# Paired-head value products, double-buffered attention weights and an eighth page slot in the second half of the value-page stream

A Trainium2 kernel in raw Bass, reviewed for correctness before it was run.

## The reference

~~~python
import jax, jax.numpy as jnp
from jax import lax
import numpy as np
D_MODEL = 1024
BATCH = 1
SEQ = 512
DEPTH = 2
DEC_BATCH = 8
DEC_SEQ = 1
PAST_LEN = 2048
PAGE_SIZE = 128
N_A = DEPTH // 2
N_B = DEPTH - N_A
PLE_DIM = 256
EPS = 1e-6
GLA_HEADS = 4
GLA_DK = D_MODEL // 2
GLA_DV = D_MODEL
GLA_HK = GLA_DK // GLA_HEADS
GLA_HV = GLA_DV // GLA_HEADS
GATE_RANK = 16
GATE_NORM = 16.0
CHUNK = 64
GLA_IN = 2 * GLA_DK + 2 * GLA_DV + GATE_RANK
SB_HEADS = 16
SB_HD = D_MODEL // SB_HEADS
SB_WIDTH = SB_HEADS * SB_HD
Q_BLOCK = 128
SB_BIAS_INIT = -8.0
kernel_name = 'yoco_gla_stickbreaking_step'
def rms_norm(x, g):
    xf = x.astype(jnp.float32)
    y = xf * lax.rsqrt(jnp.mean(xf * xf, axis=-1, keepdims=True) + EPS)
    return (y * g.astype(jnp.float32)).astype(x.dtype)
def gla_chunked(q, k, v, gk, s0):
    B, L, H, DK = q.shape
    DV = v.shape[-1]
    c = min(CHUNK, L)
    n = -(-L // c)
    pad = n * c - L
    def prep(a):
        a = jnp.pad(a.astype(jnp.float32), ((0, 0), (0, pad), (0, 0), (0, 0)))
        return a.reshape(B, n, c, H, a.shape[-1]).transpose(0, 3, 1, 2, 4)
    qc, kc, vc, gc = prep(q), prep(k), prep(v), prep(gk)
    b = jnp.cumsum(gc, axis=3)
    b_last = b[:, :, :, -1:, :]
    q_in = qc * jnp.exp(b)
    k_in = kc * jnp.exp(-b)
    causal = jnp.tril(jnp.ones((c, c), dtype=bool))
    att = jnp.where(causal, jnp.einsum('bhnik,bhnjk->bhnij', q_in, k_in), 0.0)
    o_intra = jnp.einsum('bhnij,bhnjv->bhniv', att, vc)
    chunk_kv = jnp.einsum('bhnck,bhncv->bhnkv', kc * jnp.exp(b_last - b), vc)
    decay = jnp.exp(b_last[:, :, :, 0, :])
    if s0 is None:
        s0 = jnp.zeros((B, H, DK, DV), jnp.float32)
    def step(s, inp):
        dcy, kv = inp
        return dcy[..., None] * s + kv, s
    s_final, s_starts = lax.scan(step, s0.astype(jnp.float32),
                                 (jnp.moveaxis(decay, 2, 0), jnp.moveaxis(chunk_kv, 2, 0)))
    s_starts = jnp.moveaxis(s_starts, 0, 2)
    o_inter = jnp.einsum('bhnck,bhnkv->bhncv', q_in, s_starts)
    o = (o_intra + o_inter).transpose(0, 2, 3, 1, 4).reshape(B, n * c, H, DV)[:, :L]
    return o, s_final
def gla_mixer(hn, w_in, w_gk2, b_gk, g_out, w_out, s0):
    B, L, _ = hn.shape
    proj = hn @ w_in
    i1, i2 = GLA_DK, 2 * GLA_DK
    i3, i4 = i2 + GLA_DV, i2 + 2 * GLA_DV
    q = proj[..., :i1].reshape(B, L, GLA_HEADS, GLA_HK) * (GLA_HK ** -0.5)
    k = proj[..., i1:i2].reshape(B, L, GLA_HEADS, GLA_HK)
    v = proj[..., i2:i3].reshape(B, L, GLA_HEADS, GLA_HV)
    g = proj[..., i3:i4]
    gk = jax.nn.log_sigmoid((proj[..., i4:] @ w_gk2 + b_gk).astype(jnp.float32)) / GATE_NORM
    gk = gk.reshape(B, L, GLA_HEADS, GLA_HK)
    o, s = gla_chunked(q, k, v, gk, s0)
    o = rms_norm(o, g_out).astype(hn.dtype).reshape(B, L, GLA_DV) * jax.nn.silu(g)
    return o @ w_out, s
def stick_breaking(q, k, v, bias, q_pos, k_pos):
    B, Lq, H, D = q.shape
    qb = min(Q_BLOCK, Lq)
    nb = -(-Lq // qb)
    pad = nb * qb - Lq
    qblocks = jnp.pad(q, ((0, 0), (0, pad), (0, 0), (0, 0))).reshape(B, nb, qb, H, D).transpose(1, 0, 2, 3, 4)
    pblocks = jnp.pad(q_pos, (0, pad)).reshape(nb, qb)
    scale = D ** -0.5
    bias_f = bias.astype(jnp.float32)[None, :, None, None]
    def one_block(args):
        qblk, pos = args
        z = jnp.einsum('bqhd,bkhd->bhqk', qblk, k).astype(jnp.float32) * scale + bias_f
        mask = k_pos[None, :] < pos[:, None]
        log_keep = jnp.where(mask, jax.nn.log_sigmoid(-z), 0.0)
        later = lax.cumsum(log_keep, axis=3, reverse=True) - log_keep
        a = jnp.where(mask, jnp.exp(jax.nn.log_sigmoid(z) + later), 0.0)
        return jnp.einsum('bhqk,bkhd->bqhd', a.astype(v.dtype), v)
    out = lax.map(one_block, (qblocks, pblocks))
    return out.transpose(1, 0, 2, 3, 4).reshape(B, nb * qb, H, D)[:, :Lq]
def sb_mixer(hn, w_in, bias, w_out, k_all, v_all, q_pos, k_pos):
    B, L, _ = hn.shape
    proj = hn @ w_in
    q = proj[..., :SB_WIDTH].reshape(B, L, SB_HEADS, SB_HD)
    g = proj[..., SB_WIDTH:]
    o = stick_breaking(q, k_all, v_all, bias, q_pos, k_pos).reshape(B, L, SB_WIDTH) * jax.nn.silu(g)
    return o @ w_out
def shared_kv(h, g_kv, w_kv):
    B, L, _ = h.shape
    kv = rms_norm(h, g_kv) @ w_kv
    k = kv[..., :SB_WIDTH].reshape(B, L, SB_HEADS, SB_HD)
    v = kv[..., SB_WIDTH:].reshape(B, L, SB_HEADS, SB_HD)
    return k, v
def ple_add(h, p_i, g, w_gate, w_up):
    gate = jax.nn.sigmoid(rms_norm(h, g) @ w_gate)
    return h + gate * (p_i @ w_up)
def run_group(x, p, gla_s0, k_past, v_past, g_pre, w_ple_gate, w_ple_up, g_ple,
              gla_w_in, gla_w_gk2, gla_b_gk, gla_g_out, gla_w_out,
              g_kv, w_kv, sb_w_in, sb_bias, sb_w_out, g_final):
    L = x.shape[1]
    past = 0 if k_past is None else k_past.shape[1]
    q_pos = past + jnp.arange(L, dtype=jnp.int32)
    k_pos = jnp.arange(past + L, dtype=jnp.int32)
    h = x
    states = []
    k_new = v_new = k_all = v_all = None
    for i in range(DEPTH):
        hn = rms_norm(h, g_pre[i])
        if i < N_A:
            s0 = None if gla_s0 is None else gla_s0[i]
            out, s = gla_mixer(hn, gla_w_in[i], gla_w_gk2[i], gla_b_gk[i], gla_g_out[i], gla_w_out[i], s0)
            states.append(s.astype(x.dtype))
        else:
            j = i - N_A
            out = sb_mixer(hn, sb_w_in[j], sb_bias[j], sb_w_out[j], k_all, v_all, q_pos, k_pos)
        h = h + out
        h = ple_add(h, p[i], g_ple[i], w_ple_gate[i], w_ple_up[i])
        if i == N_A - 1:
            k_new, v_new = shared_kv(h, g_kv, w_kv)
            if k_past is None:
                k_all, v_all = k_new, v_new
            else:
                k_all = jnp.concatenate([k_past.astype(k_new.dtype), k_new], axis=1)
                v_all = jnp.concatenate([v_past.astype(v_new.dtype), v_new], axis=1)
    return rms_norm(h, g_final), jnp.stack(states), k_new, v_new
def setup_inputs(seed: int = 0) -> dict:
    key = jax.random.key(seed)
    ks = jax.random.split(key, 24)
    n_pages = PAST_LEN // PAGE_SIZE
    n_pool = (DEC_BATCH * n_pages * 5) // 4
    def nrm(k, shape, scale=1.0):
        return jax.random.normal(k, shape, jnp.float32) * scale
    perm = jax.random.permutation(ks[5], n_pool)[:DEC_BATCH * n_pages]
    page_table = perm.reshape(DEC_BATCH, n_pages).astype(jnp.int32)
    return {
        'x_prompt': nrm(ks[0], (BATCH, SEQ, D_MODEL)),
        'x_sample': nrm(ks[1], (DEC_BATCH, DEC_SEQ, D_MODEL)),
        'state_gla': nrm(ks[2], (N_A, DEC_BATCH, GLA_HEADS, GLA_HK, GLA_HV), 0.3),
        'cache_k': nrm(ks[3], (n_pool, PAGE_SIZE, SB_HEADS, SB_HD)),
        'cache_v': nrm(ks[4], (n_pool, PAGE_SIZE, SB_HEADS, SB_HD)),
        'page_table': page_table,
        'p_prompt': nrm(ks[6], (DEPTH, BATCH, SEQ, PLE_DIM)),
        'p_sample': nrm(ks[7], (DEPTH, DEC_BATCH, DEC_SEQ, PLE_DIM)),
        'g_pre': 1.0 + nrm(ks[8], (DEPTH, D_MODEL), 0.05),
        'w_ple_gate': nrm(ks[9], (DEPTH, D_MODEL, D_MODEL), D_MODEL ** -0.5),
        'w_ple_up': nrm(ks[10], (DEPTH, PLE_DIM, D_MODEL), 0.5 * PLE_DIM ** -0.5),
        'g_ple': 1.0 + nrm(ks[11], (DEPTH, D_MODEL), 0.05),
        'gla_w_in': nrm(ks[12], (N_A, D_MODEL, GLA_IN), D_MODEL ** -0.5),
        'gla_w_gk2': nrm(ks[13], (N_A, GATE_RANK, GLA_DK), GATE_RANK ** -0.5),
        'gla_b_gk': nrm(ks[14], (N_A, GLA_DK), 0.1),
        'gla_g_out': 1.0 + nrm(ks[15], (N_A, GLA_HV), 0.05),
        'gla_w_out': nrm(ks[16], (N_A, GLA_DV, D_MODEL), 0.5 * GLA_DV ** -0.5),
        'g_kv': 1.0 + nrm(ks[17], (D_MODEL,), 0.05),
        'w_kv': nrm(ks[18], (D_MODEL, 2 * SB_WIDTH), D_MODEL ** -0.5),
        'sb_w_in': nrm(ks[19], (N_B, D_MODEL, 2 * SB_WIDTH), D_MODEL ** -0.5),
        'sb_bias': SB_BIAS_INIT + nrm(ks[22], (N_B, SB_HEADS), 0.3),
        'sb_w_out': nrm(ks[20], (N_B, SB_WIDTH, D_MODEL), 0.5 * SB_WIDTH ** -0.5),
        'g_final': 1.0 + nrm(ks[21], (D_MODEL,), 0.05),
    }
def reference(x_prompt, x_sample, state_gla, cache_k, cache_v, page_table, p_prompt, p_sample,
              g_pre, w_ple_gate, w_ple_up, g_ple, gla_w_in, gla_w_gk2, gla_b_gk, gla_g_out, gla_w_out,
              g_kv, w_kv, sb_w_in, sb_bias, sb_w_out, g_final):
    weights = (g_pre, w_ple_gate, w_ple_up, g_ple, gla_w_in, gla_w_gk2, gla_b_gk, gla_g_out, gla_w_out,
               g_kv, w_kv, sb_w_in, sb_bias, sb_w_out, g_final)
    y_prompt, state_gla_prompt, k_prompt, v_prompt = run_group(x_prompt, p_prompt, None, None, None, *weights)
    db, n_pages = page_table.shape
    k_past = cache_k[page_table].reshape(db, n_pages * PAGE_SIZE, SB_HEADS, SB_HD)
    v_past = cache_v[page_table].reshape(db, n_pages * PAGE_SIZE, SB_HEADS, SB_HD)
    y_sample, state_gla_sample, k_sample, v_sample = run_group(x_sample, p_sample, state_gla, k_past, v_past, *weights)
    return (y_prompt, y_sample, state_gla_prompt, state_gla_sample, k_prompt, v_prompt, k_sample, v_sample)
_drawn_inputs = setup_inputs
def setup_inputs(seed=0):
    import zlib
    import numpy as np
    out = dict(_drawn_inputs(seed))
    spreads = {}
    factors = {'cache_k': 8.0,
     'cache_v': 7.744,
     'g_ple': 8.0,
     'gla_g_out': 4.168,
     'sb_w_in': 8.0,
     'sb_bias': 8.0,
     'sb_w_out': 7.562}
    for name, (base, spread) in spreads.items():
        noise = np.random.default_rng([zlib.crc32(name.encode()), seed]).standard_normal(out[name].shape)
        drawn = base * np.exp(spread * noise) if base else spread * noise
        out[name] = __import__('jax').numpy.asarray(drawn.astype(out[name].dtype))
    for name, factor in factors.items():
        out[name] = (out[name] * factor).astype(out[name].dtype)
    return out
~~~

## The kernel before

This version passed the check below.

Parts that the change does not touch are left out, as marked.

~~~python
import concourse.bass as bass
from concourse import mybir
from contextlib import ExitStack
F32 = mybir.dt.float32
F32R = mybir.dt.float32r
BF16 = mybir.dt.bfloat16
I32 = mybir.dt.int32
ALU = mybir.AluOpType
ACT = mybir.ActivationFunctionType
AX = mybir.AxisListType
P = 128
D = 1024
KT = D // P
NP_TOK = 512
NS = 8
T = NP_TOK + NS
H2 = T // 2
TB = NP_TOK // P
PLE = 256
EPS = 1e-6
GH, HK, HV = 4, 128, 256
CH = 64
NCH = NP_TOK // CH
RANK = 16
GATE_NORM = 16.0
SH, HD = 16, 64
NPG = 16
PAST = P * NPG
NPAGES = NS * NPG
NEG = -1e30
SW = 32
SV = HV // P
PHASES = {}
# ... lines 34 to 40 left out
NJOBS = _j
WITH_SAMPLES = ("g1", "K", "V", "wo1", "ple1")
UNSPLIT = ("wo0", "ple0", "q1", "g1")
GFINAL, GOUT, BGK, NVEC = 40, 48, 50, 54
X_SETS = ("A", "B", "A", "B", "B", "B", "A")
X_GAIN = (0, GOUT, 16, 8, 32, None, 24)
X_SPLIT = (0, 4, 5, 6)
S_STAGES = (("qk", 8), ("v", 8), ("g", 8), ("wo", 8), ("up", 2), ("ple", 8), ("q1", 8))
S_BLOCKS = [(name, k) for name, n in S_STAGES for k in range(n)]
S_FIRST = {name: sum(n for _, n in S_STAGES[:i]) for i, (name, _) in enumerate(S_STAGES)}
S_DONE = {name: S_FIRST[name] + n for name, n in S_STAGES}
S_BANK = {"qk": 2, "v": 6, "g": 2, "wo": 5, "up": 6, "ple": 7, "q1": 5}
S_WIDE = S_FIRST["q1"]
NSB = len(S_BLOCKS)
PAGES_AT = {}
for _name, _c in (("v", (0, 0, 0, 2, 2, 2, 2, 2)), ("g", (2,) * 8), ("wo0", (5,) * 6 + (4,) * 2), ("ple0", (4,) * 8),
                  ("q1", (4,) * 8)):
    for _u in range(PHASES[_name][1]):
        PAGES_AT[PHASES[_name][0] + _u] = _c[_u]
PAGES_THROUGH = {}
_n = 0
for _j in range(PHASES["g1"][0]):
    _n = min(NPAGES, _n + PAGES_AT.get(_j, 0))
    PAGES_THROUGH[_j] = _n
assert _n == NPAGES
FEW = PAGES_THROUGH[PHASES["wo0"][0] - 1]
SLOT_OF = [i % 8 if i < S_WIDE else (i - S_WIDE) % 4 for i in range(NSB)]
SLOT_OF += [n % 4 if n < FEW else (4, 5, 6, 0, 1, 2, 3)[(n - FEW) % 7] for n in range(2 * NPAGES)]
SLOT_TURN, SLOT_LAST = [], []
for _e, _s in enumerate(SLOT_OF):
    _before = [i for i in range(_e) if SLOT_OF[i] == _s]
    SLOT_TURN.append(len(_before) + 1)
    SLOT_LAST.append(_before[-1] if _before else None)
QUAD = 4
PAIR_BUF, PAIR_TURN = {}, {}
for _p in range(1, NJOBS // 2):
    _first = PHASES[UNSPLIT[0]][0] // 2
    _native = _first <= _p < PHASES["K"][0] // 2
    PAIR_BUF[_p] = (1, 0, 2, 3)[(_p - _first) % 4] if _native else _p % 2
    PAIR_TURN[_p] = sum(b == PAIR_BUF[_p] for b in PAIR_BUF.values())
assert PHASES[UNSPLIT[0]][0] // 2 % 2 == 1
ZW = NPG * P + SH
ZBANKS = ((1, 256, (1,)), (0, 512, (0, 2)), (2, 512, (3,)))
ZB = {0: (0, 0), 2: (0, P), 1: (1, 0), 3: (2, 0)}
PSEG = {0: 0, 2: 128, 1: 512, 3: 768}
SEG = {0: 0, 2: 129, 1: 514, 3: 771}
NZ = P * (1 + 2 + 3 + 4)
AB = {0: (3, 0), 1: (4, 0), 3: (4, 384), 2: (1, 256)}
AO = {0: 0, 1: 512, 3: 896, 2: 1024}
# ... lines 90 to 119 left out
QUADS = NPAGES // QUAD
PER_SAMPLE = NPG // QUAD
# ... lines 122 to 132 left out
def build(nc, x_prompt, x_sample, state_gla, cache_k, cache_v, page_table, p_prompt, p_sample,
# ... lines 134 to 136 left out
    with ExitStack() as ctx:
        top = [(nc.sbuf_base + 63) // 64 * 64]
        def at(name, shape, dt, offset):
            return nc.alloc_sbuf_tensor_at(name, shape, dt, offset=offset)
        def size(shape, dt=F32):
            n = 2 if dt == BF16 else 4
            for s in shape[1:]:
# ... lines 144 to 219 left out
        states = new("states", [P, NCH, HV])
        gE, gD = ([at(f"{n}{i}", [P, NP_TOK], F32, off_states + (2 * i + e) * size([P, NP_TOK])) for i in range(2)]
                  for e, n in enumerate(("gE", "gD")))
        end_gla = top[0]
        xin = at("xin", [P, TB, D], F32, off_phase)
        vrows = at("vrows", [NVEC, P], F32, off_s0)
        s0 = at("s0", [P, NS * GH, HV], F32, off_s0)
        assert off_s0 + size([P, NS * GH, HV]) <= off_small
        w_up0 = at("w_up0", [P, 2, D], F32, off_phase + 2 * size([P, KT, T]))
        pT0 = at("pT0", [P, 2, NP_TOK], F32, off_small)
        oP = offA + size([P, KT, T])
        pin0 = at("pin0", [P, TB, PLE], F32, oP)
        xn = {1: at("xn1", [P, KT, T], F32, offA), 2: at("xn2", [P, KT, T], F32, offB), 3: at("xn3", [P, KT, T], F32, oP)}
        xb_hi, xb_lo = (at(n, [P, KT, T], F32R, offB + i * size([P, KT, T])) for i, n in enumerate(("xb_hi", "xb_lo")))
        top[0] = offA
        q1T = new("q1T", [P, KT, NP_TOK])
        K1T = new("K1T", [P, KT, T])
        assert top[0] <= off_phase
        top[0] = offB + 2 * size([P, KT, T])
        g1T = new("g1T", [P, KT, T])
        off_V1 = top[0]
        V1 = new("V1", [P, TB, D])
        assert end_gla <= nc.sbuf_usable_end
        off_slots = nc.sbuf_usable_end // 64 * 64 - 4 * D * 4
        assert off_slots >= off_gla and off_slots + D * 4 >= top[0]
        slot += [at(f"slot{4 + i}", [P, D], F32, off_slots + (1 + i) % 4 * D * 4) for i in range(4)]
        w_up1 = at("w_up1", [P, 2, D], F32, off_V1)
        pT1 = at("pT1", [P, 2, T], F32, off_V1 + size([P, 2, D]))
        pin1 = at("pin1", [P, TB, PLE], F32, offA)
        ps1 = at("ps1", [NS, PLE], F32, offA + size([P, TB, PLE]))
        ystage = at("ystage", [P, TB, D], F32, offB)
        ysrow = at("ysrow", [NS, D], F32, offB + size([P, TB, D]))
        bmask, ob = qb[:, 0, :], qb[:, 1, :]
        ssig = at("ssig", [P, PAST], F32, off_zq + size([P, ZW]))
        scum = at("scum", [P, PAST + 1], F32, off_V1)
        pz = size([P, NZ + 4])
        psig = [at(f"psig{i}", [P, NZ], F32, offB + i * pz) for i in range(2)]
        pcum = [at(f"pcum{i}", [P, NZ + 4], F32, offB + (2 + i) * pz) for i in range(2)]
        pat = at("pat", [P, NZ], F32, offB + 4 * pz)
        w_unsplit = [w_raw[:, 0, :], w_raw[:, 1, :]] + [at(f"w_unsplit{i}", [P, 2048], F32, off_split + i * 8192)[:] for i in range(2)]
        pp = [ctx.enter_context(nc.psum_tensor(f"pp{i}", [P, 2, 512], F32)) for i in range(4)]
        bank = [pp[i // 2][:, i % 2, :] for i in range(8)]
        sA = {name: bank[b][:, 0:HV] for name, b in S_BANK.items()}
        sB, sC = bank[3], bank[2]
        def chunk_bank(c):
            return bank[6 + c % 2][:, (c // 2 % 2) * HV:(c // 2 % 2 + 1) * HV]
        sems = {}
        def S(name):
            if name not in sems:
                sems[name] = ctx.enter_context(nc.semaphore(name))
            return sems[name]
        block = ctx.enter_context(nc.Block())
        def weight_pair_source(p):
            name = phase_of(2 * p)
            o = (2 * p - PHASES[name][0]) * P
            w, c0 = {"q": (gla_w_in[0], 0), "k": (gla_w_in[0], 512), "v": (gla_w_in[0], 1024),
                     "g": (gla_w_in[0], 2048), "wo0": (gla_w_out[0], 0), "ple0": (w_ple_gate[0], 0),
                     "q1": (sb_w_in[0], 0), "g1": (sb_w_in[0], D), "K": (w_kv, 0), "V": (w_kv, D),
                     "wo1": (sb_w_out[0], 0), "ple1": (w_ple_gate[1], 0)}[name]
            return w.rearrange("(k p) n -> p k n", p=P)[:, :, c0 + o:c0 + o + 2 * P]
        def raw_pair(p):
            return w_raw[:, p % 2, :].rearrange("p (k n) -> p k n", k=KT)
# ... lines 282 to 314 left out
        def _(sp):
            for r0, n, v in ((0, 16, g_pre), (16, 16, g_ple), (32, 8, g_kv), (GFINAL, 8, g_final),
                             (GOUT, 2, gla_g_out), (BGK, 4, gla_b_gk)):
                flat = v if len(v.shape) == 1 else v.rearrange("a b -> (a b)")
                sp.dma_start(vrows[r0:r0 + n, :], flat.rearrange("(r c) -> r c", c=P)).then_inc(S("vec_in"), 16)
            sp.dma_start(biasrow[0:1, 0:SH], sb_bias).then_inc(S("bias_in"), 16)
            sp.wait_ge(S("s_zero"), 2)
            for g in range(GH):
                sp.dma_start(xs[SW * g:SW * g + NS, :], x_sample[:, 0, g * HV:(g + 1) * HV]).then_inc(S("xs_in"), 16)
            sp.dma_start(psS[0:NS, :], p_sample[0, :, 0, :]).then_inc(S("xs_in"), 16)
            def slot_free(e):
# ... lines 326 to 330 left out
                elif before < NSB + NPAGES:
                    n = before - NSB
                    if on_act(n):
                        sp.wait_ge(S("k_act"), summed_by_act(n + 1))
                    else:
                        sp.wait_ge(S("k_used"), n + 1 - summed_by_act(n + 1))
                else:
                    sp.wait_ge(S("v_used"), (before - NSB - NPAGES) // QUAD + 1)
            def load_block(i):
                name, k = S_BLOCKS[i]
                w, c0 = {"qk": (gla_w_in[0], 0), "v": (gla_w_in[0], 1024), "g": (gla_w_in[0], 2048), "wo": (gla_w_out[0], 0),
                         "up": (w_ple_up[0], 0), "ple": (w_ple_gate[0], 0), "q1": (sb_w_in[0], 0)}[name]
                slot_free(i)
                sp.dma_start(slot[SLOT_OF[i]][:], w[k * P:(k + 1) * P, c0:c0 + D]).then_inc(S(f"slot_in{SLOT_OF[i]}"), 16)
            for i in range(S_FIRST["g"]):
                load_block(i)
                if i == 1:
                    sp.dma_start(w2[:, :], gla_w_gk2[0]).then_inc(S("w2_in"), 16)
                    sp.dma_start(ptab[0:1, :], page_table.rearrange("b n -> (b n)").rearrange("(o n) -> o n", o=1)).then_inc(S("ptab_in"), 16)
            sp.wait_ge(S("gcol_t"), 1)
            sp.dma_start(s0[:, :, :], state_gla[0].rearrange("b h k v -> k (b h) v")).then_inc(S("s0_in"), 16)
            for i in range(S_FIRST["g"], NSB):
                load_block(i)
            def load_page(n):
                idx = sp.value_load(ptab[0:1, n % NPAGES:n % NPAGES + 1], min_val=0, max_val=cache_k.shape[0] - 1)
                slot_free(NSB + n)
                s = SLOT_OF[NSB + n]
                src = cache_k if n < NPAGES else cache_v
                sp.dma_start(slot[s][:], src[bass.ds(idx, 1)].rearrange("o t h d -> (o t) (h d)")).then_inc(S(f"slot_in{s}"), 16)
            sp.wait_ge(S("ptab_in"), 16)
            for n in range(2 * NPAGES):
                if n == FEW:
                    sp.wait_ge(S("o_mm"), GH)
                    sp.wait_ge(S("st_out"), 16 * GH)
                    sp.dma_start(w_up0[:, :, :], w_ple_up[0].rearrange("(k p) n -> p k n", p=P)).then_inc(S("up_in"), 16)
                load_page(n)
            sp.wait_ge(S("z_p"), len(ZBANKS) * SH)
            sp.dma_start(pin1[:, :, :], p_prompt[1, 0].rearrange("(b p) d -> p b d", p=P)).then_inc(S("p1_in"), 16)
            sp.dma_start(ps1[:, :], p_sample[1, :, 0, :]).then_inc(S("p1_in"), 16)
            for k in range(KT):
                sp.wait_ge(S("y_out"), k + 1)
                sp.dma_start(y_prompt[0].rearrange("(b p) d -> p b d", p=P)[:, :, k * P:(k + 1) * P],
                             ystage[:, :, k * P:(k + 1) * P]).then_inc(S("results"), 16)
# ... lines 374 to 382 left out
        def _(pool):
# ... lines 384 to 415 left out
            def sum_squares(n):
                pool.wait_ge(S("sq"), n + 1)
                if n % KT == 0:
                    pool.wait_ge(S("kv_ss"), 64)
                    if n > 3 * KT:
                        pool.wait_ge(S("ss_mm"), n // KT - 3)
                    nc.gpsimd.tensor_copy(sqacc[:], work[:, n % 2, :]).then_inc(S("sq_added"), 1)
                else:
                    pool.wait_ge(S("sq_added"), n - 3 * KT)
                    nc.gpsimd.tensor_tensor(sqacc[:], sqacc[:], work[:, n % 2, :], ALU.add).then_inc(S("sq_added"), 1)
            def multiply_pages(job):
                for n in pages_at(job):
                    if on_pool(n):
                        s = SLOT_OF[NSB + n]
                        pool.wait_ge(S("qb_in"), n // NPG + 1)
                        pool.wait_ge(S(f"slot_in{s}"), 16 * SLOT_TURN[NSB + n])
                        nc.gpsimd.tensor_tensor(slot[s][:], slot[s][:], qb[:, (n // NPG) % 2, :],
                                                ALU.mult).then_inc(S("k_mul_pool"), 1)
# ... lines 434 to 448 left out
            nc.gpsimd.affine_select(out=part, in_=part, compare_op=ALU.not_equal, fill=1.0, base=96,
                                    pattern=[[1, SH], [0, HD]], channel_multiplier=-1).then_inc(S("bmask"), 1)
            for n in range(3 * KT, 5 * KT):
                sum_squares(n)
        @block.scalar
        def _(act):
# ... lines 455 to 490 left out
            def square(n, src):
                if n >= 3 * KT + 2:
                    act.wait_ge(S("sq_added"), n - 3 * KT - 1)
                elif n >= 2:
                    act.wait_ge(S("sq_summed"), n - 1)
                nc.scalar.activation(work[:, n % 2, 0:tokens_of((0, 2, 3, 5, 6)[n // KT])], src, ACT.Square).then_inc(S("sq"), 1)
            def rms(i):
                if i < 3:
                    act.wait_ge(S("sq_summed"), KT * (i + 1))
                else:
                    act.wait_ge(S("ss_mm"), i - 2)
# ... lines 502 to 587 left out
            def v_rows(u):
                act.wait_ge(S("v_t"), u + 1)
                if u == 0:
                    act.wait_ge(S("ss_out"), 16)
                nc.scalar.copy(vtok[:, :, u * P:(u + 1) * P], bank[4].rearrange("p (b n) -> p b n", b=TB)).then_inc(S("v_out"), 1)
            def decays_ln(h):
                if h == 0:
# ... lines 595 to 619 left out
            def o_copies(h):
# ... lines 621 to 626 left out
                nc.scalar.activation(work[:, 0, 0:NP_TOK], bank[6], ACT.Square)
                nc.scalar.activation(work[:, 1, 0:NP_TOK], bank[7], ACT.Square).then_inc(S("o_out"), 1)
            def o_rms(h):
                act.wait_ge(S("oss_mm"), h + 1)
# ... lines 631 to 700 left out
            def kv_tile(t):
# ... lines 702 to 716 left out
                if t % 4 == 3:
                    out = (k_sample if t < 8 else v_sample)[:, 0].rearrange("b h d -> b (h d)")
                    c0 = (u - 3) * P
                    act.dma_start(out[:, c0:c0 + 512], sqacc[0:NS, 0:512]).then_inc(S("kv_ss"), 16)
                if t == 15:
                    act.dma_start(v_prompt[0].rearrange("(b p) h d -> p b (h d)", p=P), V1[:, :, :]).then_inc(S("v_st"), 16)
            def sample_sigmoids(g):
                act.wait_ge(S("z_t"), g + 1)
                c = slice(g * 512, (g + 1) * 512)
                nc.scalar.activation(scum[:, c], bank[6 + g % 2], ACT.Sigmoid, bias=nbiascol[:], scale=-HD ** -0.5)
                nc.scalar.activation(ssig[:, c], bank[6 + g % 2], ACT.Sigmoid, bias=biascol[:],
                                     scale=HD ** -0.5).then_inc(S("s1_sig"), 1)
            def sample_weights_out(g):
                act.wait_ge(S("a_t"), g + 1)
                nc.scalar.copy(zs[:, g * 512:(g + 1) * 512], bank[6 + g % 2]).then_inc(S("zs_out"), 1)
            def head_sigmoids(h):
                if h >= 2:
                    act.wait_ge(S("at_t"), h - 1)
                for e, (bk, cols, blocks) in enumerate(ZBANKS):
# ... lines 736 to 741 left out
                    nc.scalar.activation(psig[h % 2][:, p0:p0 + cols], bank[bk][:, 0:cols], ACT.Sigmoid,
                                         bias=biasbc[:, h:h + 1], scale=HD ** -0.5).then_inc(S("sig_p"), 1)
            for i in range(24):
                j = PHASES["g1"][0] + i
                if i < 8:
# ... lines 747 to 750 left out
                    if i >= 2:
                        act.wait_ge(S("silu"), 8 + i - 1)
                    sigmoid_tile(16 + i, g1T[:, i, :], work[:, 2 + i % 2, :])
                    if i in (1, 2):
                        sample_sigmoids(2 * i - 2)
                        sample_sigmoids(2 * i - 1)
                    if i >= 4:
                        x_hi(4 * KT + 2 * i - 8, hT[:, 2 * i - 8, :])
                        x_hi(4 * KT + 2 * i - 7, hT[:, 2 * i - 7, :])
                    if i in (5, 6):
                        sample_weights_out(2 * i - 10)
                        sample_weights_out(2 * i - 9)
                if i >= 7:
                    split_hi(j + 1)
                if i >= KV_LAG + 8:
                    kv_tile(i - KV_LAG - 8)
            for t in range(16 - KV_LAG, 16):
                kv_tile(t)
            head_sigmoids(0)
            for h in range(SH):
                if h + 1 < SH:
                    head_sigmoids(h + 1)
            act.wait_ge(S("o_p"), SH)
            act.wait_ge(S("v_st"), 16)
            act.dma_start(w_up1[:, :, :], w_ple_up[1].rearrange("(k p) n -> p k n", p=P)).then_inc(S("up_in"), 16)
            act.wait_ge(S("so1_used"), NS)
            for i in range(KT):
                x_hi(5 * KT + i, g1T[:, i, :])
            for u in range(8):
                j = PHASES["wo1"][0] + u
                split_hi(j + 1)
                act.wait_ge(S("evac"), tiles_through(j))
                if u == 0:
                    for c in range(2):
                        embedding(c, 3 + c, pT1, bank[4 + c])
                        nc.scalar.copy(pT1[:, c, NP_TOK:T], bank[6 + c][:, 0:NS]).then_inc(S("p_out"), 1)
                x_hi(6 * KT + u, hT[:, u, :])
                square(3 * KT + u, hT[:, u, :])
            for u in range(8):
# ... lines 790 to 793 left out
                act.wait_ge(S("evac"), tiles_through(j))
                sigmoid_tile(24 + u, work[:, 2 + u % 2, :], work[:, 2 + u % 2, :])
                act.wait_ge(S("h_new"), 8 + u + 1)
                square(4 * KT + u, hT[:, u, :])
# ... lines 798 to 803 left out
        def _(dve):
# ... lines 805 to 845 left out
            nc.vector.tensor_copy(biasrow[0:1, SH:P].rearrange("o (b h) -> o b h", h=SH),
                                  biasrow[0:1, 0:SH].unsqueeze(1).to_broadcast([1, NS - 1, SH])).then_inc(S("bias_row"), 1)
            dve.wait_ge(S("gcol"), 1)
            dve.wait_ge(S("s_t"), 1)
# ... lines 850 to 936 left out
            def score_pages(job, part=0, parts=1):
                pages = pages_at(job - 1)
                for n in pages[len(pages) * part // parts:len(pages) * (part + 1) // parts]:
# ... lines 940 to 944 left out
                    else:
                        dve.wait_ge(S("qb_in"), b + 1)
                        dve.wait_ge(S(f"slot_in{SLOT_OF[NSB + n]}"), 16 * SLOT_TURN[NSB + n])
                        own.then(nc.vector.tensor_tensor(at, at, qb[:, b % 2, :], ALU.mult))
                    nc.vector.tensor_reduce(zall[:, n % NPG, b * SH:(b + 1) * SH], at.rearrange("p (h d) -> p h d", d=HD),
# ... lines 950 to 1007 left out
            for u in range(8):
# ... lines 1009 to 1013 left out
                dve.wait_ge(S("sigm"), u + 1)
                nc.vector.tensor_tensor(gT[:, u, :], gT[:, u, :], work[:, 2 + u % 2, 0:NP_TOK], ALU.mult).then_inc(S("silu"), 1)
                if u % 2 == 0:
                    dve.wait_ge(S("att_mm"), h + 1)
                    nc.vector.copy_predicated(attT[:, h % 2, :].rearrange("p (b n) -> p b n", b=TB), attm,
                                              bank[5].rearrange("p (b n) -> p b n", b=TB)).then_inc(S("att_out"), 1)
                else:
                    state_steps(h)
# ... lines 1022 to 1056 left out
            def sample_rows(b):
                dve.wait_ge(S("v_used"), (b + 1) * PER_SAMPLE)
                if b == 0:
                    dve.wait_ge(S("bmask"), 1)
# ... lines 1061 to 1067 left out
            for i in range(24):
# ... lines 1069 to 1076 left out
                if i < 8:
# ... lines 1078 to 1081 left out
                    dve.wait_ge(S("sigm"), 16 + u + 1)
                    nc.vector.tensor_tensor(g1T[:, u, :], g1T[:, u, :], work[:, 2 + u % 2, :], ALU.mult).then_inc(S("silu"), 1)
                elif i < 16:
                    normed(j, K1T[:, u, :])
# ... lines 1086 to 1099 left out
            for i in range(2):
                for q in range(TB):
                    c = SEG[q] + (q + 1) * P
                    own.did(nc.vector.memset(pcum[i][:, c:c + 1], 1.0))
            def head_products(h):
                A, C = psig[h % 2], pcum[h % 2]
                for e, (_, _, blocks) in enumerate(ZBANKS):
                    dve.wait_ge(S("sig_p"), h * len(ZBANKS) + e + 1)
                    for q in blocks:
                        n, s = (q + 1) * P, SEG[q]
                        rev = C[:, s + n - 1:s - 1:-1] if s else C[:, n - 1::-1]
                        own.did(nc.vector.tensor_tensor_scan(rev, rev, ones[:, 0:1].to_broadcast([P, n]), 1.0,
                                                             ALU.mult, ALU.mult))
                own.wait()
                for q in range(TB):
                    n, s = (q + 1) * P, SEG[q]
                    a = A[:, PSEG[q]:PSEG[q] + n]
                    last = nc.vector.tensor_tensor(a, a, C[:, s + 1:s + n + 1], ALU.mult)
                last.then_inc(S("a_p"), 1)
            def gate_pair(i):
                dve.wait_ge(S("o_p"), 2 * i + 2)
                nc.vector.tensor_tensor(g1T[:, i, 0:NP_TOK], bank[5], g1T[:, i, 0:NP_TOK], ALU.mult).then_inc(S("u1_out"), 1)
            def head_weights(h):
                dve.wait_ge(S("at_t"), h + 1)
                if h:
                    dve.wait_ge(S("o_p"), h)
                for bk, b0, c0, n in ((3, 0, 0, 512), (4, 0, 512, 512), (1, 256, 1024, 256)):
                    last = nc.vector.tensor_copy(pat[:, c0:c0 + n], bank[bk][:, b0:b0 + n])
                last.then_inc(S("at_out"), 1)
            head_products(0)
            for h in range(SH):
                quad = 16 + h
                if quad % PER_SAMPLE == 0:
                    sample_rows(quad // PER_SAMPLE - 1)
                if h % 2 == 0 and h:
                    gate_pair(h // 2 - 1)
                head_weights(h)
                if quad % PER_SAMPLE == 0:
                    sample_gate(quad // PER_SAMPLE - 1)
                if h + 1 < SH:
                    head_products(h + 1)
            gate_pair(SH // 2 - 1)
            sample_rows(NS - 1)
            sample_gate(NS - 1)
# ... lines 1144 to 1163 left out
        def _(pe):
# ... lines 1165 to 1171 left out
            def s_sum(i):
                pe.wait_ge(S("s_sq"), i)
                c = (0, 0, 2, 3)[i]
                nc.tensor.matmul(sC[:, 320:321], fold[:], ssq[:, c:c + 1], start=True, stop=True).then_inc(S("s_fold"), 1)
            def s_rows(name, hs):
                n = dict(S_STAGES)[name]
                out = sA[name]
                for k in range(n):
                    i = S_FIRST[name] + k
                    pe.wait_ge(S(f"slot_in{SLOT_OF[i]}"), 16 * SLOT_TURN[i])
                    w = slot[SLOT_OF[i]]
                    x = pTs[:, k, :] if name == "up" else hs[:, k % SV, SW * (k // SV):SW * (k // SV + 1)]
# ... lines 1184 to 1249 left out
            def add_squares(i, k):
# ... lines 1251 to 1255 left out
                if i < 2:
                    nc.tensor.matmul(bank[7], ones[:], sq[:, 0:NP_TOK], **flags).then_inc(S("sq_summed"), 1)
                    return
                for t in range(2):
                    last = nc.tensor.matmul(pp[3][:, t, 0:H2], ones[:], sq[:, t * H2:(t + 1) * H2], **flags)
                last.then_inc(S("sq_summed"), 1)
            def square_sum(i):
                pe.wait_ge(S("sq_added"), KT * (i - 2))
# ... lines 1264 to 1266 left out
                last.then_inc(S("ss_mm"), 1)
            def token_major(src, done, samples=True):
                for b in range(TB):
                    last = nc.tensor.transpose(bank[4][:, b * P:(b + 1) * P], src[:, b * P:(b + 1) * P], ident[:])
# ... lines 1271 to 1294 left out
            nc.tensor.matmul(sC[:, 416:416 + SH], ones[0:1, :], biasrow[0:1, 0:SH], start=True, stop=True)
            nc.tensor.matmul(sC[:, 432:433], biasrow[0:1, :], ones[0:1, 0:1], start=True, stop=True).then_inc(S("bias_mm"), 1)
            pe.wait_ge(S("x_in"), 16)
            pe.wait_ge(S("gcol"), 1)
# ... lines 1299 to 1316 left out
            s_rows("qk", hsA)
            product(0, 0, wait_x=True)
            pe.wait_ge(S("s_qk"), 3)
            nc.tensor.transpose(sB[:, 0:P], qkS[:, 0:P], ident[:])
# ... lines 1321 to 1332 left out
            for h in range(GH):
                nc.tensor.matmul(bank[4 + h], w2[:, h * P:(h + 1) * P], sqacc[0:RANK, 0:NP_TOK],
                                 start=True, stop=True).then_inc(S("gk_mm"), 1)
            def s_outer(b):
                if b == 0:
# ... lines 1338 to 1342 left out
                for h in range(GH):
                    nc.tensor.matmul(bank[4 + h][:, b % 2 * HV:(b % 2 + 1) * HV], kmask[SW * h:SW * (h + 1), b, :],
                                     vS[SW * h:SW * (h + 1), :], start=True, stop=True).then_inc(S("s_outer"), 1)
            def s_attend(b):
                if b == 0:
# ... lines 1348 to 1410 left out
            def gla_states(h):
# ... lines 1412 to 1414 left out
                for c in range(NCH):
# ... lines 1416 to 1418 left out
                    nc.tensor.matmul(chunk_bank(c), kdtok[r:r + CH, h % 2, c // 2, :], vtok[r:r + CH, c // 2, h * HV:(h + 1) * HV],
                                     start=True, stop=True).then_inc(S("kv_mm"), 1)
            def gla_output(h):
                pe.wait_ge(S("att_out"), h + 1)
# ... lines 1423 to 1440 left out
            for u in range(8):
# ... lines 1442 to 1453 left out
                queries_at(PHASES["g"][0] + u)
            def embedded(pin, c, bk):
                for b in range(TB):
                    last = nc.tensor.transpose(bank[bk][:, b * P:(b + 1) * P], pin[:, b, c * P:(c + 1) * P], ident[:])
# ... lines 1458 to 1487 left out
            def kv_transposes(t):
                pe.wait_ge(S("evac"), PHASES["K"][2] + t + 1)
                if t:
                    pe.wait_ge(S("kv_out"), t)
                token_major(K1T[:, t, :] if t < 8 else work[:, 2 + t % 2, :], S("kv_t"))
            def sample_scores_back(g):
                if g == 0:
                    pe.wait_ge(S("k_used"), NPAGES - summed_by_act(NPAGES))
                    pe.wait_ge(S("k_act"), summed_by_act(NPAGES))
                    pe.wait_ge(S("r_sqrt"), 3)
                if g >= 2:
                    pe.wait_ge(S("s1_sig"), g - 1)
                for c in range(4):
                    last = nc.tensor.transpose(bank[6 + g % 2][:, c * P:(c + 1) * P], zall[:, g * 4 + c, :], ident[:])
                last.then_inc(S("z_t"), 1)
            def sample_weights_back(g):
                if g == 0:
                    pe.wait_ge(S("a_s"), 1)
                if g >= 2:
                    pe.wait_ge(S("zs_out"), g - 1)
                for c in range(4):
                    j = g * 4 + c
                    last = nc.tensor.transpose(bank[6 + g % 2][:, c * P:(c + 1) * P], ssig[:, j * P:(j + 1) * P], ident[:])
                last.then_inc(S("a_t"), 1)
            def scores(h):
                i, r = h // 2, (h % 2) * HD
                for e, (bk, _, blocks) in enumerate(ZBANKS):
                    if h:
                        pe.wait_ge(S("sig_p"), (h - 1) * len(ZBANKS) + e + 1)
                    for q in blocks:
                        c0, n = ZB[q][1], (q + 1) * P
                        nc.tensor.matmul(bank[bk][:, c0 + n - P:c0 + n], identb[:], maskneg[:],
                                         start=(q != 2), stop=False, skip_group_check=True)
                    for q in blocks:
                        c0, n = ZB[q][1], (q + 1) * P
                        last = nc.tensor.matmul(bank[bk][:, c0:c0 + n], q1T[r:r + HD, i, q * P:(q + 1) * P],
                                                K1T[r:r + HD, i, 0:n], start=False, stop=True, skip_group_check=True)
                    last.then_inc(S("z_p"), 1)
            def weights_back(h):
                pe.wait_ge(S("a_p"), h + 1)
                if h:
                    pe.wait_ge(S("at_out"), h)
                for kb in (0, 1, 3, 2):
                    bk, c0 = AB[kb]
                    if bk == ZBANKS[0][0] and h + 1 < SH:
                        pe.wait_ge(S("sig_p"), (h + 1) * len(ZBANKS) + 1)
                    for q in range(kb, TB):
                        last = nc.tensor.transpose(bank[bk][:, c0 + (q - kb) * P:c0 + (q - kb + 1) * P],
                                                   psig[h % 2][:, PSEG[q] + kb * P:PSEG[q] + (kb + 1) * P], ident[:])
                last.then_inc(S("at_t"), 1)
            def values(h):
                r = (h % 2) * HD
                pe.wait_ge(S("at_out"), h + 1)
                if h >= 2 and h % 2 == 0:
                    pe.wait_ge(S("u1_out"), h // 2)
                for kb in range(TB):
                    n = (TB - kb) * P
                    last = nc.tensor.matmul(bank[5][r:r + HD, kb * P:NP_TOK], V1[:, kb, h * HD:(h + 1) * HD],
                                            pat[:, AO[kb]:AO[kb] + n], start=(kb == 0), stop=(kb == TB - 1),
                                            skip_group_check=True)
                last.then_inc(S("o_p"), 1)
            def value_quad(m0):
                b, j0 = m0 // NPG, m0 % NPG
                e0 = NSB + NPAGES + m0
                for e in range(e0, e0 + QUAD):
                    pe.wait_ge(S(f"slot_in{SLOT_OF[e]}"), 16 * SLOT_TURN[e])
                if j0 == 0 and b:
                    pe.wait_ge(S("so1_used"), b)
                for t in range(2):
                    for g in range(QUAD):
                        c = (j0 + g) * P + b * SH
                        last = nc.tensor.matmul(pp[3][32 * g:32 * g + 32, t, :], zs[:, c:c + 32],
                                                slot[SLOT_OF[e0 + g]][:, t * 512:(t + 1) * 512],
                                                start=(j0 == 0), stop=(j0 == NPG - QUAD), skip_group_check=True)
                last.then_inc(S("v_used"), 1)
            def sample_features(b):
                pe.wait_ge(S("ob"), b + 1)
                for i in range(KT):
                    last = nc.tensor.matmul(bank[6][:, i:i + 1], ob[:, i * P:(i + 1) * P], ones[:, 0:1], start=True, stop=True)
                last.then_inc(S("sf_mm"), 1)
            pe.wait_ge(S("qb_in"), NS)
            for i in range(24):
# ... lines 1570 to 1577 left out
                    pe.wait_ge(S("zs_out"), 4)
                    pe.wait_ge(S("zs_pad"), 1)
                if i >= 8:
                    if i > 8 and (i - 8) % PER_SAMPLE == 0:
                        sample_features((i - 8) // PER_SAMPLE - 1)
                    value_quad(QUAD * (i - 8))
                if i >= KV_LAG + 8:
                    kv_transposes(i - KV_LAG - 8)
            for t in range(16 - KV_LAG, 16):
                kv_transposes(t)
            scores(0)
            pe.wait_ge(S("kv_out"), 16)
            for h in range(SH):
                if h + 1 < SH:
                    scores(h + 1)
                weights_back(h)
                if (16 + h) % PER_SAMPLE == 0:
                    sample_features((16 + h) // PER_SAMPLE - 1)
                    values(h)
                    value_quad(QUAD * (16 + h))
                else:
                    value_quad(QUAD * (16 + h))
                    values(h)
            sample_features(NS - 1)
            pe.wait_ge(S("so1_used"), NS)
            pe.wait_ge(S("p1_in"), 32)
            pe.wait_ge(S("u1_out"), KT)
            for c in range(2):
                embedded(pin1, c, 4 + c)
                nc.tensor.transpose(bank[6 + c][:, 0:NS], ps1[:, c * P:(c + 1) * P],
                                    ident[0:NS, 0:NS]).then_inc(S("pt"), 1)
            for u in range(8):
                product(PHASES["wo1"][0] + u, 5 * KT, wait_x=(u == 0))
            up_tile1(0)
            for u in range(8):
                product(PHASES["ple1"][0] + u, 6 * KT, wait_x=(u == 0))
                if u:
                    up_tile1(u)
# ... lines 1616 to 1618 left out
            for k in range(KT):
                pe.wait_ge(S("y_t"), k + 1)
                if k >= 2:
                    pe.wait_ge(S("y_out"), k - 1)
                src = work[:, 2 + k % 2, :]
                for b in range(TB):
                    nc.tensor.transpose(bank[4 + k % 2][:, b * P:(b + 1) * P], src[:, b * P:(b + 1) * P], ident[:])
                nc.tensor.transpose(bank[6 + k % 2][0:NS, 0:P], src[:, NP_TOK:T], ident[:]).then_inc(S("yt_t"), 1)
KV_LAG = 1
_INS = ['x_prompt', 'x_sample', 'state_gla', 'cache_k', 'cache_v', 'page_table', 'p_prompt', 'p_sample',
        'g_pre', 'w_ple_gate', 'w_ple_up', 'g_ple', 'gla_w_in', 'gla_w_gk2', 'gla_b_gk', 'gla_g_out', 'gla_w_out',
        'g_kv', 'w_kv', 'sb_w_in', 'sb_bias', 'sb_w_out', 'g_final']
_OUTS = [(1, 512, 1024), (8, 1, 1024), (1, 1, 4, 128, 256), (1, 8, 4, 128, 256),
         (1, 512, 16, 64), (1, 512, 16, 64), (8, 1, 16, 64), (8, 1, 16, 64)]
def kernel(**inputs):
# ... lines 1634 to 1639 left out
    for name in _INS:
        a = _np.ascontiguousarray(inputs[name])
        arrays[f"in_{name}_dram"] = a
        args.append(nc.dram_tensor(f"in_{name}_dram", a.shape, _mybir.dt.from_np(a.dtype), kind="ExternalInput").ap())
    for i, shape in enumerate(_OUTS):
        args.append(nc.dram_tensor(f"out_{i}_dram", shape, F32, kind="ExternalOutput").ap())
# ... lines 1646 to 1649 left out
~~~

## The change

The prompt stick-breaking attention now multiplies weights by values two heads at a time. Heads 2i and 2i+1 get their own `pat` buffers, and their matmuls alternate between the lower and upper 64 rows of bank 5. The first value quad of each of samples 4 to 7 moves one head later on the tensor engine, so its wait on the previous sample's gate is already met. The last 64 value pages rotate over eight slots instead of seven, the extra one borrowed from the idle square scratch `work[:, 0:2, :]`, so a quad can load while another is consumed.

~~~diff
--- before.py
+++ after.py
@@ -64,9 +64,11 @@
     PAGES_THROUGH[_j] = _n
 assert _n == NPAGES
 FEW = PAGES_THROUGH[PHASES["wo0"][0] - 1]
 SLOT_OF = [i % 8 if i < S_WIDE else (i - S_WIDE) % 4 for i in range(NSB)]
-SLOT_OF += [n % 4 if n < FEW else (4, 5, 6, 0, 1, 2, 3)[(n - FEW) % 7] for n in range(2 * NPAGES)]
+SLOT_OF += [n % 4 if n < FEW else (4, 5, 6, 0, 1, 2, 3)[(n - FEW) % 7] for n in range(NPAGES + NPAGES // 2)]
+_next = [SLOT_OF[-7 + i] for i in range(7)] + [8]
+SLOT_OF += [_next[n % 8] for n in range(NPAGES // 2)]
 SLOT_TURN, SLOT_LAST = [], []
 for _e, _s in enumerate(SLOT_OF):
     _before = [i for i in range(_e) if SLOT_OF[i] == _s]
     SLOT_TURN.append(len(_before) + 1)
@@ -242,8 +244,9 @@
         assert end_gla <= nc.sbuf_usable_end
         off_slots = nc.sbuf_usable_end // 64 * 64 - 4 * D * 4
         assert off_slots >= off_gla and off_slots + D * 4 >= top[0]
         slot += [at(f"slot{4 + i}", [P, D], F32, off_slots + (1 + i) % 4 * D * 4) for i in range(4)]
+        slot.append(work[:, 0:2, :].rearrange("p a b -> p (a b)")[:, 0:D])
         w_up1 = at("w_up1", [P, 2, D], F32, off_V1)
         pT1 = at("pT1", [P, 2, T], F32, off_V1 + size([P, 2, D]))
         pin1 = at("pin1", [P, TB, PLE], F32, offA)
         ps1 = at("ps1", [NS, PLE], F32, offA + size([P, TB, PLE]))
@@ -254,9 +257,10 @@
         scum = at("scum", [P, PAST + 1], F32, off_V1)
         pz = size([P, NZ + 4])
         psig = [at(f"psig{i}", [P, NZ], F32, offB + i * pz) for i in range(2)]
         pcum = [at(f"pcum{i}", [P, NZ + 4], F32, offB + (2 + i) * pz) for i in range(2)]
-        pat = at("pat", [P, NZ], F32, offB + 4 * pz)
+        pat = [at(f"pat{i}", [P, NZ], F32, offB + (4 + i) * pz) for i in range(2)]
+        assert 6 * pz <= 2 * size([P, KT, T])
         w_unsplit = [w_raw[:, 0, :], w_raw[:, 1, :]] + [at(f"w_unsplit{i}", [P, 2048], F32, off_split + i * 8192)[:] for i in range(2)]
         pp = [ctx.enter_context(nc.psum_tensor(f"pp{i}", [P, 2, 512], F32)) for i in range(4)]
         bank = [pp[i // 2][:, i % 2, :] for i in range(8)]
         sA = {name: bank[b][:, 0:HV] for name, b in S_BANK.items()}
@@ -354,8 +358,10 @@
             def load_page(n):
                 idx = sp.value_load(ptab[0:1, n % NPAGES:n % NPAGES + 1], min_val=0, max_val=cache_k.shape[0] - 1)
                 slot_free(NSB + n)
                 s = SLOT_OF[NSB + n]
+                if s == 8 and SLOT_TURN[NSB + n] == 1:
+                    sp.wait_ge(S("sq_summed"), 3 * KT)
                 src = cache_k if n < NPAGES else cache_v
                 sp.dma_start(slot[s][:], src[bass.ds(idx, 1)].rearrange("o t h d -> (o t) (h d)")).then_inc(S(f"slot_in{s}"), 16)
             sp.wait_ge(S("ptab_in"), 16)
             for n in range(2 * NPAGES):
@@ -769,9 +775,9 @@
             head_sigmoids(0)
             for h in range(SH):
                 if h + 1 < SH:
                     head_sigmoids(h + 1)
-            act.wait_ge(S("o_p"), SH)
+            act.wait_ge(S("o_p"), SH // 2)
             act.wait_ge(S("v_st"), 16)
             act.dma_start(w_up1[:, :, :], w_ple_up[1].rearrange("(k p) n -> p k n", p=P)).then_inc(S("up_in"), 16)
             act.wait_ge(S("so1_used"), NS)
             for i in range(KT):
@@ -1116,16 +1122,16 @@
                     a = A[:, PSEG[q]:PSEG[q] + n]
                     last = nc.vector.tensor_tensor(a, a, C[:, s + 1:s + n + 1], ALU.mult)
                 last.then_inc(S("a_p"), 1)
             def gate_pair(i):
-                dve.wait_ge(S("o_p"), 2 * i + 2)
+                dve.wait_ge(S("o_p"), i + 1)
                 nc.vector.tensor_tensor(g1T[:, i, 0:NP_TOK], bank[5], g1T[:, i, 0:NP_TOK], ALU.mult).then_inc(S("u1_out"), 1)
             def head_weights(h):
                 dve.wait_ge(S("at_t"), h + 1)
-                if h:
-                    dve.wait_ge(S("o_p"), h)
+                if h >= 2:
+                    dve.wait_ge(S("o_p"), h // 2)
                 for bk, b0, c0, n in ((3, 0, 0, 512), (4, 0, 512, 512), (1, 256, 1024, 256)):
-                    last = nc.vector.tensor_copy(pat[:, c0:c0 + n], bank[bk][:, b0:b0 + n])
+                    last = nc.vector.tensor_copy(pat[h % 2][:, c0:c0 + n], bank[bk][:, b0:b0 + n])
                 last.then_inc(S("at_out"), 1)
             head_products(0)
             for h in range(SH):
                 quad = 16 + h
@@ -1510,8 +1516,10 @@
                     last = nc.tensor.transpose(bank[6 + g % 2][:, c * P:(c + 1) * P], ssig[:, j * P:(j + 1) * P], ident[:])
                 last.then_inc(S("a_t"), 1)
             def scores(h):
                 i, r = h // 2, (h % 2) * HD
+                if h >= 2:
+                    pe.wait_ge(S("at_out"), h - 1)
                 for e, (bk, _, blocks) in enumerate(ZBANKS):
                     if h:
                         pe.wait_ge(S("sig_p"), (h - 1) * len(ZBANKS) + e + 1)
                     for q in blocks:
@@ -1534,18 +1542,19 @@
                     for q in range(kb, TB):
                         last = nc.tensor.transpose(bank[bk][:, c0 + (q - kb) * P:c0 + (q - kb + 1) * P],
                                                    psig[h % 2][:, PSEG[q] + kb * P:PSEG[q] + (kb + 1) * P], ident[:])
                 last.then_inc(S("at_t"), 1)
-            def values(h):
-                r = (h % 2) * HD
-                pe.wait_ge(S("at_out"), h + 1)
-                if h >= 2 and h % 2 == 0:
-                    pe.wait_ge(S("u1_out"), h // 2)
+            def values(i):
+                pe.wait_ge(S("at_out"), 2 * i + 2)
+                if i:
+                    pe.wait_ge(S("u1_out"), i)
                 for kb in range(TB):
                     n = (TB - kb) * P
-                    last = nc.tensor.matmul(bank[5][r:r + HD, kb * P:NP_TOK], V1[:, kb, h * HD:(h + 1) * HD],
-                                            pat[:, AO[kb]:AO[kb] + n], start=(kb == 0), stop=(kb == TB - 1),
-                                            skip_group_check=True)
+                    for e in range(2):
+                        h, r = 2 * i + e, e * HD
+                        last = nc.tensor.matmul(bank[5][r:r + HD, kb * P:NP_TOK], V1[:, kb, h * HD:(h + 1) * HD],
+                                                pat[e][:, AO[kb]:AO[kb] + n], start=(kb == 0), stop=(kb == TB - 1),
+                                                skip_group_check=True)
                 last.then_inc(S("o_p"), 1)
             def value_quad(m0):
                 b, j0 = m0 // NPG, m0 % NPG
                 e0 = NSB + NPAGES + m0
@@ -1589,16 +1598,17 @@
             pe.wait_ge(S("kv_out"), 16)
             for h in range(SH):
                 if h + 1 < SH:
                     scores(h + 1)
+                if (15 + h) % PER_SAMPLE == 0:
+                    value_quad(QUAD * (15 + h))
                 weights_back(h)
                 if (16 + h) % PER_SAMPLE == 0:
                     sample_features((16 + h) // PER_SAMPLE - 1)
-                    values(h)
-                    value_quad(QUAD * (16 + h))
                 else:
                     value_quad(QUAD * (16 + h))
-                    values(h)
+                if h % 2:
+                    values(h // 2)
             sample_features(NS - 1)
             pe.wait_ge(S("so1_used"), NS)
             pe.wait_ge(S("p1_in"), 32)
             pe.wait_ge(S("u1_out"), KT)
~~~

## The check

The check is the build for the chip, then a run in the instruction-level simulator with its race detector on. The run must end, and the outputs must be finite and agree with the reference within bounds. The ways it can end:

A. it passes
B. a data race: two accesses to the same memory (SBUF, PSUM or DRAM) that nothing orders, a PSUM bank conflict among them
C. a semaphore race: a wait that different increments can meet, or an increment or clear that is not ordered with a wait and can change what the wait sees
D. deadlock or hang: instructions wait on each other for ever, whether the build finds the cycle, the simulator stops, or the run times out
E. NaN or inf turns up in an output or on the way
F. wrong values: finite, but they differ from the reference by more than the check allows
G. a read of memory that was never written or still holds another tile's data, or an access out of bounds
H. the build refuses the kernel: no space, an operand or instruction that the hardware rules do not allow, or a check of the builder such as low-precision accumulation
I. the chip stops the program with an error

## The review, before the run

**Slot 8 on `work` (least trusted).**
- The new slot is the first 1024 of 1040 contiguous columns of `work[:, 0:2, :]`. Its first page is n = 192+7 = 199, value page 71, quad 17.
- The earlier visible users are ACT squares and PE sums. `sp.wait_ge(S("sq_summed"), 3 * KT)` waits for 24, which three rounds of eight `add_squares` reach. By then SP has also waited for `v_used` 16 for page 198.
- The next visible user is `square(3 * KT + u)`, after ACT's `so1_used` wait of 8. That chain is slot DMA, PE wait on `slot_in8`, `v_used` 32, DVE, `so1_used`, ACT.
- V, sigmoid and output tiles use `work[:, 2 + ...]`. The left-out body of `kv_tile` could stage K rows in `work[:, 0:2]`. If so, ACT's later squares would need a wait for those stores, and none is visible. Some doubt remains.

**Slot rotation.**
- `_next` is the last seven slots, oldest first, plus 8, so every quad has four distinct slots.
- Pages 192..198 wait for quads 14 and 15. Page 200 waits for quad 16, and page 255 follows page 247, quad 29.
- `SLOT_LAST` and `SLOT_TURN` are built from the new list, so one DMA per slot semaphore is in flight. PE needs nothing that SP holds back.

**Quad order on PE.** `PER_SAMPLE` is 4. Heads 1, 5, 9 and 13 run quads (16,17), (20,21), (24,25) and (28,29). Heads 0, 4, 8 and 12 run only `sample_features`; each other head runs one quad. All of 16..31 occur once, in order.
- Quad 16 waits `so1_used` 4. DVE reaches `sample_gate(3)` after `head_weights(0)`, which needs only `weights_back(0)`; `sample_features(3)` is also issued in head 0.
- `sample_rows(4)` at DVE head 4 needs `v_used` 20, and quad 19 is issued at PE head 3. Banks 6 and 7 are not rewritten before `ob` and `so1_used`.

**`o_p` and `at_out` counts.** `o_p` now ends at 8.
- ACT waits `SH // 2` = 8, `gate_pair(i)` waits i+1, and `head_weights(h)` waits h//2, which covers the last reader of `pat[h % 2]`.
- `values(i)` waits `at_out` 2i+2, at most 16, and `u1_out` i.
- At PE head 1, `values(0)` needs `head_weights(1)`, whose inputs precede it. DVE head 2 then finds `o_p` 1. At the end, `values(7)` needs `u1_out` 7, from DVE head 14. No cycle.

**Bank 1.** It holds scores in columns 0..255 and transposed weights in 256..511. The old `values(h-1)` wait kept `scores(h+1)` off the bank while DVE copied head h-1. Even heads no longer call `values`, and `pe.wait_ge(S("at_out"), h - 1)` restores exactly that order. Banks 3 and 4 keep the `at_out` wait in `weights_back`. The ACT read of bank 1 is still fenced by `sig_p`.

**Bank 5.** Two accumulation groups are now open together, on rows 0..63 and 64..127. The Trainium skill's PSUM page says a starting matmul clears written bits per bank and 32-partition quadrant. The groups use quadrants 0,1 and 2,3, and each kb=0 matmul covers all 512 columns. `value_quad` already interleaves four such groups in one bank. `last` is the final matmul in PE order.

**SBUF overlays.** NZ is 1280, so pz is about 5136 bytes and six take about 31 KB of 33,280; the assert holds even with 64-byte rounding.
- `pat[1]` lies over `xb_lo`. Its last K/V readers precede `at_t` 2 on PE.
- The next writers follow `o_p` 8, directly or through ACT. `w_up1` over V1 also waits for `o_p` 8 and `v_st`.

**Shapes, dtypes, numerics.** The slot view merges contiguous dims. All tiles in the new path are fp32, and each sum keeps its order. Each `pat` half is fully written (512+512+256) before it is read.

Chances: A 86%, B 6%, C 1%, D 2%, E 0.5%, F 2%, G 1%, H 1%, I 0.5%.
Forecast: A.

## The result

The version passed the check.

## An earlier try

An earlier version of this change deadlocked:

~~~text
DeadlockException: Deadlock detected!
simulate(): machine quiescent with 52 timeline(s) still parked — deadlock:
  core 0 I-11207: parked on DeviceAcquire { device: Engine { engine: PE, component: WAIT_STAGE }, role: OTHER, parts: DeviceParts { mask: 65535, mode: 0 } }
  core 0 I-11207: parked on SemWait { wait: SyncWait { sync_type: semaphore, id: 218, ant_name: Some("x_ready"), wait_mode: sem_ge_imm, wait_value: Some(17), wait_reg: None }, receive_overhead_ns: 29 }
  core 0 I-11208: parked on DeviceAcquire { device: Engine { engine: PE, component: WAIT_STAGE }, role: OTHER, parts: DeviceParts { mask: 65535, mode: 0 } }
  core 0 I-11209: parked on DeviceAcquire { device: Engine { engine: PE, component: WAIT_STAGE }, role: OTHER, parts: DeviceParts { mask: 65535, mode: 0 } }
  core 0 I-11210: parked on DeviceAcquire { device: Engine { engine: PE, component: WAIT_STAGE }, role: OTHER, parts: DeviceParts { mask: 65535, mode: 0 } }
  core 0 I-11211: parked on DeviceAcquire { device: Engine { engine: PE, component: WAIT_STAGE }, role: OTHER, parts: DeviceParts { mask: 65535, mode: 0 } }
[cut]
~~~

From that version to this one:

~~~diff
--- before.py
+++ after.py
@@ -770,19 +770,19 @@
                     split_hi(j + 1)
                 if i >= KV_LAG + 8:
                     kv_tile(i - KV_LAG - 8)
             for t in range(16 - KV_LAG, 16):
                 kv_tile(t)
             head_sigmoids(0)
             for h in range(SH):
                 if h + 1 < SH:
                     head_sigmoids(h + 1)
-            act.wait_ge(S("o_p"), SH)
+            act.wait_ge(S("o_p"), SH // 2)
             act.wait_ge(S("v_st"), 16)
             act.dma_start(w_up1[:, :, :], w_ple_up[1].rearrange("(k p) n -> p k n", p=P)).then_inc(S("up_in"), 16)
             act.wait_ge(S("so1_used"), NS)
             for i in range(KT):
                 x_hi(5 * KT + i, g1T[:, i, :])
             for u in range(8):
                 j = PHASES["wo1"][0] + u
                 split_hi(j + 1)
                 act.wait_ge(S("evac"), tiles_through(j))
~~~

## Which parts matter

Each of these was run through the same check:

- the change without its part at lines 358 to 773 (from `src = cache_k if n < NPAGES else cache_v`) of the kernel before: deadlocked ("DeadlockException: Deadlock detected! / simulate(): machine quiescent with 52 timeline(s) still parked — deadlock: /   core 0 I-11206: parked on DeviceAcquire { device: Engine { engine: PE, component: WAIT_STAGE }, role: OTHER, parts: DeviceParts { mask: 65535, mode: 0 } }")

## Why

**The `o_p` count, which the runs decide.** `values` used to run once per head and now runs once per pair, so `last.then_inc(S("o_p"), 1)` fires 8 times, not 16. The remaining waits fit: `gate_pair(i)` waits i + 1, `head_weights(h)` waits h // 2, and ACT waits `SH // 2` = 8.

The earlier try differs from this version only in the ACT wait, which still read `SH`, and it deadlocked. In PE order, `values(7)` gives the last increment. The transposes of `pin1` and the `wo1` products come after it.

In ACT order, the wait for 16 comes before the `w_up1` load and `x_hi(5 * KT + i, ...)`. ACT therefore waits for a count PE can no longer raise, and PE later needs operands ACT has not split.

The printed park on `x_ready` 17 fits the first `wo1` product. Set 5 is third in `X_SPLIT`, and 2 * 8 + 1 = 17. The code that raises `x_ready` is left out, and ACT's own park is not in the printed part of the message.

The version without lines 358 to 773 loses both this edit and the `sq_summed` wait, and it also deadlocks. The earlier try shows that the stale `o_p` wait is enough by itself. The effect of dropping the `sq_summed` wait alone is not run.

**Bank 1.** `scores(h)` writes columns 0..255, and `head_weights` reads columns 256..511 on all partitions. Formerly `values(h)` waited for `at_out` h + 1 in every iteration, which also kept the next scores off the bank.

Now iteration 0 has no `values`, so `scores(2)` in iteration 1 could meet DVE still copying head 0. The `sig_p` wait covers only ACT's reads. `pe.wait_ge(S("at_out"), h - 1)` supplies the lost order and is needed for even heads from 2 on. Without it a bank conflict would be expected; that is not run.

**The two `pat` buffers.** `head_weights(h)` rewrites `pat[h % 2]`. Its last reader is `values(h // 2 - 1)`, whose end is `o_p` h // 2, exactly the wait from h = 2 on. The increment sits on the last of eight matmuls of one engine, so it covers both heads. DVE already meets the same bound in `gate_pair(h // 2 - 1)`, which it runs before `head_weights(h)` for even h from 2 on, so this wait states an order that DVE has by then.

**Bank 5.** Two groups are open at once, on rows 0..63 and 64..127. Each starts with a `kb` = 0 matmul over all 512 columns, in its own quadrants. `u1_out` i holds pair i until the previous pair has been read.

**Slot 8.** The first page there is n = 199, value page 71, quad 17. SP waits for 24 `sq_summed` increments, so PE has finished reading the old squares. Later pages in the slot wait on `v_used`. The next squares in `work[:, 0:2, :]` follow ACT's `so1_used` wait of 8, which DVE reaches after `v_used` 32.

The first wait may be redundant: page 198 already waits for `v_used` 16, and PE waits for `r_sqrt` 3 in `sample_scores_back(0)`. The calls that place these on PE are partly left out.

**Moved quads.** `value_quad(64)` (quad 16) runs in PE iteration 1 and needs `so1_used` 4. DVE gives that in its head 0, after `head_weights(0)`, from `weights_back(0)` and `sample_features(3)`, both issued in PE iteration 0. DVE head 4 needs `v_used` 20, and quad 19 is issued in PE iteration 3. Neither engine waits for something behind its own wait.

**What is not settled.** Apart from the ACT wait, no line was tested by itself. The ordering inside left-out bodies rests on the pass.

## On a chip

The pass is of one simulated run; nothing shown is a run on a chip. The two groups open in bank 5 rest on the Trainium skill's PSUM page, which reports groups in different quadrants of one bank as independent on trn2. That the engines stay apart under the chip's own timing rests on the waits in the code.

## The review in hindsight

The forecast was right. The deciding step was the recount: "`o_p` now ends at 8", followed by each of its waiters, on ACT and DVE, with numbers. That check covers the very line in which the earlier try differs, and a reader applying it there would have found a wait for 16 against 8 increments before any run.

The bank 1 paragraph was also well aimed. It saw that even heads lost the order which `values` used to give, and named the wait that restores it.

Slot 8 was called the least trusted place, for the reason that left-out code might use `work`, while the ACT wait got half a line, without saying that a stale bound there hangs the program. The runs shown test the `o_p` bound alone; they do not test slot 8 alone.

## What to carry to other kernels

When a change makes an instruction that raises a semaphore run less often, recount the total and revisit every wait on it on every engine, including waits far away that only mark the end of a phase. One bound left at the old total was enough to deadlock this kernel. When a call that carried a wait runs less often, look also for PSUM banks which that wait kept apart: the Trainium skill's PSUM page says two engines in one bank and quadrant at the same time collide even at different columns.
